# A change to a kernel

A Trainium2 kernel in Tile. Each change is traced through the code before it is run; then its result is given, and at the end why.

## The inputs

From the reference program:

~~~python
D_MODEL = 2048
BATCH = 1
SEQ = 256
DEPTH = 1
NSA_HEADS = 8
NSA_KV_GROUPS = 2
NSA_HPG = NSA_HEADS // NSA_KV_GROUPS
NSA_HEAD_DIM = 128
NSA_WIDTH = NSA_HEADS * NSA_HEAD_DIM
NSA_KV_WIDTH = NSA_KV_GROUPS * NSA_HEAD_DIM
CMP_BLOCK = 32
CMP_STRIDE = 16
CMP_HIDDEN = 256
SEL_BLOCK = 64
SEL_TOP_N = 16
SEL_FORCE = 1000.0
WINDOW = 512
NSA_QBLOCK = 32
GDN_HEADS = 8
GDN_HEAD_DIM = 128
GDN_WIDTH = GDN_HEADS * GDN_HEAD_DIM
CONV_WIDTH = 4
GDN_CHUNK = 64
REL_BUCKETS = 32
REL_MAX_DIST = 128
D_FF = 4 * D_MODEL
NORM_EPS = 1e-6
IN_SPLIT_SIZES = (NSA_WIDTH, 6 * NSA_KV_WIDTH, 3 * NSA_HEADS, 3 * GDN_WIDTH, GDN_WIDTH, GDN_HEADS, GDN_HEADS, 2 * D_MODEL)
IN_COLS = NSA_WIDTH + 6 * NSA_KV_WIDTH + 3 * NSA_HEADS + 3 * GDN_WIDTH + GDN_WIDTH + GDN_HEADS + GDN_HEADS + 2 * D_MODEL
kernel_name = 'hybrid_nsa_gdn_block'
_drawn_inputs = setup_inputs
def setup_inputs(seed: int = 0) -> dict:
    key = jax.random.key(seed)
    k = jax.random.split(key, 21)
    f32 = jnp.float32
    L = DEPTH
    def normal(kk, shape, scale):
        return jax.random.normal(kk, shape, f32) * scale
    cmp_in = CMP_BLOCK * NSA_HEAD_DIM
    dt = jnp.exp(jax.random.uniform(k[12], (L, GDN_HEADS), f32, math.log(1e-3), math.log(1e-1)))
    return {
        'x': normal(k[0], (BATCH, SEQ, D_MODEL), 1.0),
        'rel_table': normal(k[1], (REL_BUCKETS, NSA_HEADS), 0.5),
        'ln1_w': 1.0 + normal(k[2], (L, D_MODEL), 0.02),
        'w_in': normal(k[3], (L, D_MODEL, IN_COLS), D_MODEL ** -0.5),
        'cmp_pe_k': normal(k[4], (L, CMP_BLOCK, NSA_HEAD_DIM), 0.1),
        'cmp_pe_v': normal(k[5], (L, CMP_BLOCK, NSA_HEAD_DIM), 0.1),
        'cmp_w1_k': normal(k[6], (L, cmp_in, CMP_HIDDEN), cmp_in ** -0.5),
        'cmp_w2_k': normal(k[7], (L, CMP_HIDDEN, NSA_HEAD_DIM), CMP_HIDDEN ** -0.5),
        'cmp_w1_v': normal(k[8], (L, cmp_in, CMP_HIDDEN), cmp_in ** -0.5),
        'cmp_w2_v': normal(k[9], (L, CMP_HIDDEN, NSA_HEAD_DIM), CMP_HIDDEN ** -0.5),
        'conv_w': normal(k[10], (L, CONV_WIDTH, 3 * GDN_WIDTH), CONV_WIDTH ** -0.5),
        'a_log': jnp.log(jax.random.uniform(k[11], (L, GDN_HEADS), f32, 1.0, 16.0)),
        'dt_bias': dt + jnp.log(-jnp.expm1(-dt)),
        'gdn_norm_w': 1.0 + normal(k[13], (L, GDN_HEAD_DIM), 0.02),
        'w_pa': normal(k[14], (L, NSA_WIDTH, D_MODEL), NSA_WIDTH ** -0.5),
        'w_pb': normal(k[15], (L, GDN_WIDTH, D_MODEL), GDN_WIDTH ** -0.5),
        'w_o': normal(k[16], (L, D_MODEL, D_MODEL), D_MODEL ** -0.5),
        'ln2_w': 1.0 + normal(k[17], (L, D_MODEL), 0.02),
        'w_up': normal(k[18], (L, D_MODEL, D_FF), D_MODEL ** -0.5),
        'w_down': normal(k[19], (L, D_FF, D_MODEL), D_FF ** -0.5),
        'ln_f_w': 1.0 + normal(k[20], (D_MODEL,), 0.02),
    }
def setup_inputs(seed=0):
    import zlib
    import numpy as np
    out = dict(_drawn_inputs(seed))
    spreads = {}
    factors = {'ln1_w': 4.618,
     'cmp_pe_k': 23.29,
     'cmp_pe_v': 28.456,
     'gdn_norm_w': 8.0,
     'ln2_w': 12.946,
     'ln_f_w': 8.258,
     'rel_table': 3.308}
    for name, (base, spread) in spreads.items():
        noise = np.random.default_rng([zlib.crc32(name.encode()), seed]).standard_normal(out[name].shape)
        drawn = base * np.exp(spread * noise) if base else spread * noise
        out[name] = jnp.asarray(drawn.astype(out[name].dtype))
    for name, factor in factors.items():
        out[name] = (out[name] * factor).astype(out[name].dtype)
    return out
~~~

## The kernel

This version passes the check below.

~~~python
import math
from contextlib import ExitStack
import numpy as np
import concourse.bass as bass
import concourse.tile as tile
from concourse import mybir
import concourse._compat as _compat
def _warn_once_fixed(msg, *args, **kwargs):
    kwargs.pop("level", None)
_compat.warn_once_per_call_stack = _warn_once_fixed
_compat.log.warn_once_per_call_stack = _warn_once_fixed
F32 = mybir.dt.float32
FR = mybir.dt.float32r
BF = mybir.dt.bfloat16
AF = mybir.ActivationFunctionType
OP = mybir.AluOpType
AX = mybir.AxisListType
T = 256
D = 2048
KD = D // 128
H = 8
HD = 128
EPS = 1e-6
NEG = -1e30
NCMP = 15
LOOK = 6
NRAW = 6
VEC_LN, VEC_CONV, VEC_NORM, VEC_ADT, VEC_PE, VEC_W2 = 0, 48, 144, 145, 161, 225
NVEC = 737
SCALE = HD ** -0.5
class Unit:
    def __init__(self, src, gemm, evac=None, cols=2048, prep=None):
        self.src, self.gemm, self.evac, self.cols, self.prep = src, gemm, evac or {}, cols, prep
def build(tc, xt, lnv, vecs, rel, onehot, win, wsm, wc, wpab, wo, wup, wdn, out):
    nc = tc.nc
    ctx = ExitStack()
    V, S, G, PE = nc.vector, nc.scalar, nc.gpsimd, nc.tensor
    cst = ctx.enter_context(tc.tile_pool(name="cst", bufs=1))
    dram = ctx.enter_context(tc.tile_pool(name="dr", bufs=1, space=bass.MemoryType.DRAM))
    stream = ctx.enter_context(tc.tile_pool(name="stream", bufs=1))
    tmp = ctx.enter_context(tc.tile_pool(name="tmp", bufs=1))
    hold = ctx.enter_context(tc.tile_pool(name="hold", bufs=1))
    psum = ctx.enter_context(tc.tile_pool(name="psum", bufs=1, space=bass.MemoryType.PSUM))
    ctx.enter_context(tc.manual_schedule())
    def sideps(name="sp"):
        return psum.tile([128, 512], F32, name=name, tag="side", bufs=4)
    def gps(name="gp"):
        return psum.tile([128, 512], F32, name=name, tag="gemm", bufs=3)
    def act(o, i, f, **kw):
        return S.activation(o, i, f, **kw)
    raws = {}
    units = []
    blocks = []
    def load(u, q, n=2):
        un = units[u]
        w = un.cols // 4
        if q % 2 == 0:
            raws[u, q // 2] = stream.tile([128, 2 * w], F32, name="raw", tag="raw", bufs=NRAW)
        o = (q % 2) * w
        nc.sync.dma_start(out=raws[u, q // 2][:, o:o + n * w], in_=un.src[:, q * w:(q + n) * w])
    whs, wls = {}, {}
    def split(b):
        u, q = blocks[b]
        w = units[u].cols // 4
        raw = raws[u, q // 2][:, (q % 2) * w:(q % 2) * w + w]
        wh = whs[b] = stream.tile([128, w], FR, name="wh", tag="wh", bufs=LOOK + 1)
        wl = wls[b] = stream.tile([128, w], FR, name="wl", tag="wl", bufs=LOOK + 1)
        act(wh, raw, AF.Copy)
        V.tensor_tensor(wl, raw, wh.bitcast(F32), op=OP.subtract)
    lnt = cst.tile([128, 3, KD], F32, name="lnt")
    nc.scalar.dma_start(out=lnt, in_=lnv)
    xT = hold.tile([128, KD, T], F32, name="xT", tag="o32")
    ln1, ln2, lnf = lnt[:, 0], lnt[:, 1], lnt[:, 2]
    xs = hold.tile([128, KD, 2 * T], FR, name="xs", tag="xs")
    vec = cst.tile([128, NVEC], F32, name="vec")
    ident = cst.tile([128, 128], F32, name="ident")
    identb = cst.tile([128, 128], BF, name="identb")
    ones = cst.tile([128, 128], F32, name="ones")
    tri = cst.tile([128, 128], F32, name="tri")
    strict = cst.tile([128, 128], F32, name="strict")
    maskneg = cst.tile([128, 128], BF, name="maskneg")
    lmask = cst.tile([128, 2, 128], F32, name="lmask")
    bmask = cst.tile([128, 4, 32], F32, name="bmask")
    sq = cst.tile([128, 128], F32, name="sq")
    id32 = cst.tile([128, 32], F32, name="id32")
    sel = cst.tile([60, 30], F32, name="sel")
    half = cst.tile([128, 2], F32, name="half")
    mhalf = cst.tile([128, 2], F32, name="mhalf")
    cpad = [cst.tile([128, 260], F32, name=f"cpad{i}") for i in range(3)]
    pcs = [cst.tile([128, 2, 128], F32, name=f"pc{i}") for i in range(2)]
    kall = cst.tile([128, 2, 527], F32, name="kall")
    vall = cst.tile([128, 2, 2, 2, 128], F32, name="vall")
    vcp = cst.tile([128, 2, 128], F32, name="vcp")
    tabl = cst.tile([33, 8], F32, name="tabl")
    zs = cst.tile([128, T], F32, name="zs")
    R = cst.tile([128, T], F32, name="R")
    R2 = R
    sqs = cst.tile([128, T], F32, name="sqs")
    gb = cst.tile([128, 2, 40], F32, name="gb")
    gg = cst.tile([128, 2, 8], F32, name="gg")
    eG = cst.tile([128, 8], F32, name="eG")
    neG = cst.tile([128, 8], F32, name="neG")
    eR = cst.tile([128, 8], F32, name="eR")
    tvec = dram.tile([8, 512], F32, name="tvec")
    tskew = dram.tile([128, 8, 512], F32, name="tskew")
    ldr = [dram.tile([4, 32, 2, 32], F32, name=f"ldr{i}") for i in range(3)]
    G.memset(half, 0.5)
    def consts_pool():
        G.memset(ones, 1.0)
        G.memset(zs, 0.0)
        G.memset(mhalf, -0.5)
        G.affine_select(ident, ones, pattern=[[1, 128]], compare_op=OP.is_equal, fill=0.0, base=0,
                        channel_multiplier=-1)
        G.affine_select(tri, ones, pattern=[[1, 128]], compare_op=OP.is_ge, fill=0.0, base=0,
                        channel_multiplier=-1)
        G.affine_select(strict, ones, pattern=[[-1, 128]], compare_op=OP.is_gt, fill=0.0, base=0,
                        channel_multiplier=1)
        G.affine_select(maskneg, zs[:, :128], pattern=[[1, 128]], compare_op=OP.is_ge, fill=NEG, base=0,
                        channel_multiplier=-1)
        G.tensor_copy(identb, ident)
        G.memset(lmask, 0.0)
        for b in range(2):
            G.memset(lmask[64 * b + 32:64 * b + 64, 0, 64 * b:64 * b + 32], -1.0)
        G.memset(lmask[64:128, 1, 0:64], -1.0)
        G.memset(bmask, 0.0)
        for b in range(4):
            G.memset(bmask[32 * b:32 * b + 32, b, :], 1.0)
        G.tensor_tensor(id32, ident[:, 0:32], ident[:, 32:64], op=OP.add)
        for b in range(2, 4):
            G.tensor_tensor(id32, id32, ident[:, 32 * b:32 * b + 32], op=OP.add)
        for c in cpad:
            G.memset(c[:, 0:4], 0.0)
        for p in pcs:
            G.memset(p, 0.0)
        G.tensor_tensor(sel, ident[:60, 0:30], ident[:60, 30:60], op=OP.add)
    def row_stat(sq, dst, power):
        ps = sideps()
        for c in range(2):
            PE.matmul(ps[:, c * 128:(c + 1) * 128], sq[:, c * 128:(c + 1) * 128], ones, start=True, stop=True)
        col = tmp.tile([128, 2], F32, name="rc", tag="rc", bufs=2)
        V.tensor_scalar(col, ps[:, 0:256:128], 1.0 / D, EPS, op0=OP.mult, op1=OP.add)
        if power == -0.5:
            G.tensor_tensor(col, col, mhalf, op=OP.pow)
            yield
        else:
            V.reciprocal(col, col)
        dg = tmp.tile([128, 2, 128], F32, name="dg", tag="dg", bufs=1)
        for c in range(2):
            V.tensor_scalar(dg[:, c], ident, col[:, c:c + 1], None, op0=OP.mult)
        yield
        ps = sideps()
        PE.matmul(ps[:, :T], ones, dg.rearrange("p c t -> p (c t)"), start=True, stop=True)
        act(dst, ps[:, :T], AF.Copy)
    tasks = []
    def spawn(gen):
        tasks.append(gen)
    def start(gen):
        tasks.append(gen)
        advance(gen)
    def advance(g):
        try:
            next(g)
        except StopIteration:
            tasks.remove(g)
    def wait(n):
        for _ in range(n):
            yield
    def step_tasks():
        cnt["step"] += 1
        for g in list(tasks):
            advance(g)
    def mm3(ps, wh, wl, rhs, M, first, last):
        for j, r in enumerate(rhs):
            PE.matmul(ps[:M, :], wh[:, j * M:(j + 1) * M], r, start=(first and j == 0), stop=False)
            PE.matmul(ps[:M, :T], wl[:, j * M:(j + 1) * M], r[:, :T], start=False, stop=(last and j == 3))
    def dense(rhs, M=128, nq=4, tag=None):
        st = {}
        def gemm(q, wh, wl):
            if q % nq == 0:
                st["ps"] = gps() if tag is None else psum.tile([128, 512], F32, name="gp", tag=tag, bufs=1)
            mm3(st["ps"], wh, wl, [rhs(4 * q + j) for j in range(4)], M, q % nq == 0, q % nq == nq - 1)
            return st["ps"]
        return gemm
    def xsr(k):
        return xs[:, k, :]
    def psum_add(ps, M=128):
        a = tmp.tile([128, T], F32, name="a", tag="a", bufs=2)
        act(a[:M], ps[:M, T:2 * T], AF.Copy)
        t = tmp.tile([128, T], F32, name="t", tag="t", bufs=2)
        V.tensor_tensor(t[:M], ps[:M, :T], a[:M], op=OP.add)
        return t
    pool_a2 = tc.alloc_tile_pool(name="pa2", bufs=1)
    pool_a1 = tc.alloc_tile_pool(name="pa1", bufs=1)
    PG1 = {0: 6, .5: 5, .25: 2, 1: 8, 2: 6, 8: 1}
    PG2 = {0: 4, 1: 6, 1.5: 2, 2: 4, 3: 2, 4: 1}
    def page(shape, dt=F32, name="pg", kb=1):
        return pool_a1.tile(shape, dt, name=name, tag=f"g{int(4 * kb)}", bufs=PG1[kb])
    def pagea(shape, dt=F32, name="pg", kb=1):
        return pool_a2.tile(shape, dt, name=name, tag=f"a{int(2 * kb)}", bufs=PG2[kb])
    osp = {}
    th = {}
    pp = {}
    gk, gv, gz, qt, kc, vraw = {}, {}, {}, {}, {}, {}
    cnt = {"cp": 0, "pc": 0, "at": 0, "step": 0, "last": -9, "fs": 0}
    done = set()
    def ev_gdn(h, which):
        def ev(ps):
            t = psum_add(ps)
            cp = cpad[cnt["cp"] % 3]
            cnt["cp"] += 1
            V.tensor_tensor(cp[:, 3:259], t, R, op=OP.mult)
            yield
            cw = vec[:, VEC_CONV:VEC_CONV + 96].rearrange("p (u j) -> p u j", j=4)[:, which * 8 + h, :]
            y = page([128, T], name="y")
            act(y, cp[:, 0:T], AF.Copy, scale=cw[:, 0:1])
            yield
            for j in range(1, 4):
                V.scalar_tensor_tensor(y, cp[:, j:j + T], cw[:, j:j + 1], y, op0=OP.mult, op1=OP.add)
            yield
            e = page([128, T], name="e")
            act(e, y, AF.Tanh)
            yield
            if which == 2:
                o = gv[h] = page([128, T], name="gv")
            else:
                if h not in gk:
                    gk[h] = page([128, 2, T], name="gkq", kb=2)
                o = gk[h][:, 1 - which, :]
            V.scalar_tensor_tensor(o, e, 1.0, y, op0=OP.add, op1=OP.mult)
            if which == 2:
                spawn(gdn(h))
        return ev
    def ev_z(h):
        def ev(ps):
            t = psum_add(ps)
            z = page([128, T], name="z")
            V.scalar_tensor_tensor(z, t, 0.5, R, op0=OP.mult, op1=OP.mult)
            yield
            e = page([128, T], name="ez")
            act(e, z, AF.Tanh)
            yield
            V.scalar_tensor_tensor(z, e, 1.0, z, op0=OP.add, op1=OP.mult)
            gz[h] = z
        return ev
    def ev_small(ps):
        t = psum_add(ps, 40)
        s = page([128, T], name="sm")
        V.tensor_tensor(s[:40], t[:40], R[:40], op=OP.mult)
        yield from small(s)
    def small(s):
        yield from wait(4)
        ps = sideps()
        for c in range(2):
            PE.transpose(ps[:, c * 40:(c + 1) * 40], s[:40, c * 128:(c + 1) * 128], ident[:40, :40])
        n = page([128, 2, 40], name="smn")
        V.tensor_copy(n.rearrange("p c k -> p (c k)"), ps[:, :80])
        act(gb, n, AF.Tanh, scale=0.5)
        V.tensor_scalar(gb, gb, 0.5, 0.5, op0=OP.mult, op1=OP.add)
        dtb = vec[:, VEC_ADT + 8:VEC_ADT + 16].rearrange("p (o h) -> p o h", o=1).to_broadcast([128, 2, 8])
        nal = page([128, 8], name="nal", kb=0)
        act(nal, vec[:, VEC_ADT:VEC_ADT + 8], AF.Exp)
        V.tensor_scalar(nal, nal, -1.0, None, op0=OP.mult)
        a = page([128, 2, 8], name="sa", kb=0)
        V.tensor_tensor(a, n[:, :, 24:32], dtb, op=OP.add)
        m = page([128, 6, 2, 8], name="sw")
        ab, e, y, dl, ln, ry = (m[:, i] for i in range(6))
        V.tensor_scalar(ab, a, 0.0, None, op0=OP.min)
        V.tensor_scalar(dl, a, 0.0, None, op0=OP.max)
        V.tensor_tensor(ab, ab, dl, op=OP.subtract)
        act(e, ab, AF.Exp)
        V.tensor_scalar(y, e, 1.0, None, op0=OP.add)
        act(ln, y, AF.Ln)
        V.reciprocal(ry, y)
        V.tensor_scalar(y, y, -1.0, None, op0=OP.add)
        V.tensor_tensor(e, e, y, op=OP.subtract)
        V.tensor_tensor(e, e, ry, op=OP.mult)
        V.tensor_tensor(ln, ln, e, op=OP.add)
        V.tensor_tensor(ln, ln, dl, op=OP.add)
        V.tensor_tensor(gg, ln, nal.rearrange("p (o h) -> p o h", o=1).to_broadcast([128, 2, 8]), op=OP.mult)
        yield
        yield
        yield
        yield
        ps = sideps()
        PE.matmul(ps[:, 0:8], tri, gg[:, 1, :], start=True, stop=True)
        PE.matmul(ps[:, 8:16], strict, gg[:, 0, :], start=True, stop=True)
        act(eG, ps[:, 0:8], AF.Exp)
        act(eR, ps[:, 8:16], AF.Exp)
        V.tensor_scalar(neG, eG, -1.0, None, op0=OP.mult)
        done.add("small")
    def gdn(h):
        while "small" not in done:
            yield
        def flat(t):
            return t.rearrange("p c t -> p (c t)")
        kq, vT = gk[h], gv[h]
        e1 = page([128, 2, 128], name="e1")
        for c in range(2):
            V.tensor_scalar(e1[:, c], strict, gg[:, c, h:h + 1], None, op0=OP.mult)
        yield
        pT = sideps("pT")
        for i in range(4):
            PE.transpose(pT[:, i * 128:(i + 1) * 128], kq[:, i // 2, (i % 2) * 128:(i % 2) * 128 + 128], ident)
        ss = page([128, 16], name="ss", kb=0)
        for i in range(4):
            act(sq, pT[:, i * 128:(i + 1) * 128], AF.Square, accum_out=ss[:, i:i + 1])
        kn = page([128, 128], name="kn", kb=.5)
        V.tensor_copy(kn, pT[:, 0:128])
        yield
        V.tensor_scalar(ss[:, 4:8], ss[:, 0:4], EPS, None, op0=OP.add)
        V.reciprocal(ss[:, 10:12], ss[:, 4:6])
        V.tensor_tensor(ss[:, 10:12], ss[:, 10:12], gb[:, :, 32 + h], op=OP.mult)
        V.tensor_tensor(ss[:, 12:13], ss[:, 10:11], eR[:, h:h + 1], op=OP.mult)
        V.tensor_scalar(ss[:, 6:8], ss[:, 6:8], HD * EPS, EPS, op0=OP.mult, op1=OP.add)
        G.tensor_tensor(ss[:, 8:10], ss[:, 4:6], half, op=OP.pow)
        G.tensor_scalar(kn, kn, ss[:, 12:13], None, op0=OP.mult)
        pD = sideps("pD")
        PE.matmul(pD[:, :256], identb, maskneg.rearrange("p (o t) -> p o t", o=1).to_broadcast([128, 2, 128]),
                  start=True, stop=False)
        for c in range(2):
            PE.matmul(pD[:, c * 128:(c + 1) * 128], e1[:, c], tri, start=False, stop=(c == 1))
        dec = page([128, 2, 128], name="dec")
        act(flat(dec), pD[:, :256], AF.Exp)
        yield
        pK = sideps("pK")
        for c in range(2):
            PE.matmul(pK[:, c * 256:(c + 1) * 256], kq[:, 0, c * 128:(c + 1) * 128],
                      kq[:, :, c * 128:(c + 1) * 128], start=True, stop=True)
        lq = page([128, 2, 2, 128], name="lq", kb=2)
        for c in range(2):
            V.scalar_tensor_tensor(lq[:, c], pK[:, c * 256:(c + 1) * 256].rearrange("p (a t) -> p a t", a=2),
                                   ss[:, 10 + c:11 + c],
                                   dec[:, c:c + 1, :].to_broadcast([128, 2, 128]), op0=OP.mult, op1=OP.mult)
        ld = ldr[h % 3]
        yield
        for b in range(4):
            nc.sync.dma_start(out=ld[b], in_=lq[32 * b:32 * b + 32, :, 0, 32 * b:32 * b + 32])
        pV = sideps("pV")
        for c in range(2):
            PE.transpose(pV[:, c * 128:(c + 1) * 128], vT[:, c * 128:(c + 1) * 128], ident)
        vs = page([128, 2, 128], name="vs")
        for c in range(2):
            act(vs[:, c], pV[:, c * 128:(c + 1) * 128], AF.Copy, scale=ss[:, 8 + c:9 + c])
        yield from wait(3)
        while cnt["fs"]:
            yield
        cnt["fs"] = 1
        lb = page([128, 32, 2, 32], name="lb", kb=8)
        nc.sync.dma_start(out=lb.rearrange("p j c w -> p (j c w)"),
                          in_=bass.AP(tensor=ld.tensor, offset=ld.offset, ap=[[2048, 4], [0, 32], [1, 2048]]))
        tb = page([128, 2, 32], name="tb", kb=.25)
        ft = page([128, 2, 32], name="ft", kb=.25)
        G.tensor_copy(tb, id32.rearrange("p (o w) -> p o w", o=1).to_broadcast([128, 2, 32]))
        yield from wait(4)
        for j in range(31):
            w = 31 - j
            G.tensor_tensor(ft[:, :, :w], tb[:, :, j:j + 1].to_broadcast([128, 2, w]), lb[:, j, :, j + 1:],
                            op=OP.mult)
            G.tensor_tensor(tb[:, :, j + 1:], tb[:, :, j + 1:], ft[:, :, :w], op=OP.subtract)
            if j % 2:
                yield
        cnt["fs"] = 0
        xt_ = page([128, 2, 128], name="xt")
        for c in range(2):
            G.tensor_tensor(xt_[:, c].rearrange("p (b w) -> p b w", b=4),
                            tb[:, c:c + 1, :].to_broadcast([128, 4, 32]), bmask, op=OP.mult)
        yield from wait(3)
        xm = page([128, 2, 128], name="xm")
        for lev in range(2):
            pX = sideps("pX")
            for c in range(2):
                PE.transpose(pX[:, c * 128:(c + 1) * 128], xt_[:, c], ident)
            act(flat(xm), pX[:, :256], AF.Copy)
            yield
            pA = sideps("pA")
            for c in range(2):
                PE.matmul(pA[:, c * 128:(c + 1) * 128], lq[:, c, 0, :], xm[:, c], start=True, stop=True)
            am = page([128, 2, 128], name="am")
            V.tensor_tensor(am, pA[:, :256].rearrange("p (c t) -> p c t", c=2),
                            lmask[:, lev:lev + 1, :].to_broadcast([128, 2, 128]), op=OP.mult)
            yield from wait(2)
            pB = sideps("pB")
            for c in range(2):
                PE.matmul(pB[:, c * 128:(c + 1) * 128], am[:, c], xt_[:, c], start=True, stop=True)
            V.tensor_tensor(flat(xt_), flat(xt_), pB[:, 0:256], op=OP.add)
            yield from wait(2)
        pv = sideps("pv0")
        PE.matmul(pv[:, :128], xt_[:, 0], vs[:, 0], start=True, stop=True)
        v0 = page([128, 128], name="v0", kb=.5)
        V.tensor_copy(v0, pv[:, :128])
        yield
        po = sideps("po0")
        PE.matmul(po[:, 0:128], kn, v0, start=True, stop=True)
        PE.matmul(po[:, 128:256], lq[:, 0, 1], v0, start=True, stop=True)
        st = page([128, 128], name="st", kb=.5)
        V.tensor_copy(st, po[:, 0:128])
        oo = page([128, 2, 128], name="oo")
        act(oo[:, 0], po[:, 128:256], AF.Copy)
        yield
        pq = sideps("pq")
        for a in range(2):
            PE.matmul(pq[:, a * 128:(a + 1) * 128], kq[:, a, 128:256], st, start=True, stop=True)
        V.scalar_tensor_tensor(vs[:, 1], pq[:, 0:128], neG[:, h:h + 1], vs[:, 1], op0=OP.mult, op1=OP.add)
        act(oo[:, 1], pq[:, 128:256], AF.Copy, scale=eG[:, h:h + 1])
        yield
        pv = sideps("pv1")
        PE.matmul(pv[:, :128], xt_[:, 1], vs[:, 1], start=True, stop=True)
        v1 = page([128, 128], name="v1", kb=.5)
        act(v1, pv[:, :128], AF.Copy)
        yield
        po = sideps("po1")
        PE.matmul(po[:, :128], lq[:, 1, 1], v1, start=True, stop=True)
        V.tensor_tensor(oo[:, 1], po[:, :128], oo[:, 1], op=OP.add)
        yield
        for c in range(2):
            act(sq, oo[:, c], AF.Square, accum_out=ss[:, c:c + 1])
        yield
        V.scalar_tensor_tensor(ss[:, 0:2], ss[:, 0:2], 1.0 / HD, ss[:, 6:8], op0=OP.mult, op1=OP.add)
        G.tensor_tensor(ss[:, 2:4], ss[:, 0:2], mhalf, op=OP.pow)
        yield
        for c in range(2):
            act(oo[:, c], oo[:, c], AF.Copy, scale=ss[:, 2 + c:3 + c])
        yield
        while h not in gz:
            yield
        pO = sideps("pO")
        for c in range(2):
            PE.transpose(pO[:, c * 128:(c + 1) * 128], oo[:, c], ident)
        ob = page([128, T], name="ob")
        V.scalar_tensor_tensor(ob, pO[:, :T], vec[:, VEC_NORM:VEC_NORM + 1], gz[h], op0=OP.mult, op1=OP.mult)
        yield
        o = osp["t"]
        act(o[:, 8 + h, :T], ob, AF.Copy)
        yield
        V.tensor_tensor(o[:, 8 + h, T:], ob, o[:, 8 + h, :T].bitcast(F32), op=OP.subtract)
        done.add(("gdn", h))
    def ev_k(g, w):
        def ev(ps):
            t = psum_add(ps)
            V.tensor_tensor(bass.AP(tensor=kall.tensor, offset=kall[:, g, w * 128:w * 128 + 1].offset,
                                    ap=[kall.ap[0], [271, 2], [1, 128]]),
                            t.rearrange("p (c k) -> p c k", c=2), R.rearrange("p (c k) -> p c k", c=2), op=OP.mult)
            done.add(("k", g, w))
            yield
        return ev
    def ev_v(g, w):
        def ev(ps):
            t = psum_add(ps)
            x = pagea([128, T], name="vx")
            V.tensor_tensor(x, t, R, op=OP.mult)
            yield
            yield
            p = sideps("pvt")
            for c in range(2):
                PE.transpose(p[:, c * 128:(c + 1) * 128], x[:, c * 128:(c + 1) * 128], ident)
            act(vall[:, g, w].rearrange("p c d -> p (c d)"), p[:, :256], AF.Copy)
            done.add(("v", g, w))
        return ev
    def ev_c(kind, g):
        def ev(ps):
            t = psum_add(ps)
            if kind not in kc:
                kc[kind] = pagea([128, 2, T], name="kc", kb=2)
            V.tensor_tensor(kc[kind][:, g], t, R, op=OP.mult)
            yield
        return ev
    cst_ = {}
    def cmp_prep(kind, u):
        def prep():
            s, r0 = divmod(8 * u, 16)
            f = pagea([128, 8, 2, NCMP], name="cf")
            src = kc[kind].rearrange("p g (n r) -> p g n r", r=16)[:, :, s:s + NCMP, r0:r0 + 8]
            pe = vec[:, VEC_PE + 32 * kind + 8 * u:VEC_PE + 32 * kind + 8 * u + 8]
            for g in range(2):
                V.tensor_tensor(f[:, :, g, :], src[:, g].rearrange("p n r -> p r n"),
                                pe.rearrange("p (r o) -> p r o", o=1).to_broadcast([128, 8, NCMP]), op=OP.add)
            yield
            sf = pagea([128, 8, 60], FR, name="sf", kb=2)
            f2 = f.rearrange("p r g n -> p r (g n)")
            act(sf[:, :, 0:30], f2, AF.Copy)
            yield
            V.tensor_tensor(sf[:, :, 30:60], f2, sf[:, :, 0:30].bitcast(F32), op=OP.subtract)
            cst_[kind, u] = sf
        return prep
    def cmp_gemm(kind, u):
        def gemm(q, wh, wl):
            if u == 0 and q == 0:
                cst_["ps"] = psum.tile([128, 512], F32, name="cps", tag="cmp", bufs=1)
            sf, ps = cst_[kind, u], cst_["ps"]
            for j in range(2):
                p = q * 2 + j
                first, last = (u == 0 and p == 0), (u == 3 and p == 7)
                PE.matmul(ps[:60, :T], sf[:, p, :], wh[:, j * T:(j + 1) * T], start=first, stop=False)
                PE.matmul(ps[:60, :T], sf[:, p, :], wl[:, j * T:(j + 1) * T], start=False, stop=last)
            return ps
        return gemm
    def ev_cmp(kind):
        def ev(ps):
            hc = pagea([60, T], name="hc")
            act(hc, ps[:60, :T], AF.Copy)
            yield
            p = sideps("pcs")
            for i in range(2):
                PE.matmul(p[:, 30 * i:30 * i + 30], hc[:, i * 128:(i + 1) * 128], sel, start=True, stop=True)
            w = pagea([128, 4, 60], name="gl")
            x, u, v, y = (w[:, i] for i in range(4))
            V.tensor_copy(x, p[:, :60])
            V.tensor_tensor(u, x, x, op=OP.mult)
            V.tensor_scalar(u, u, 0.044715, 1.0, op0=OP.mult, op1=OP.add)
            V.tensor_tensor(u, u, x, op=OP.mult)
            yield
            act(v, u, AF.Tanh, scale=math.sqrt(2.0 / math.pi))
            if kind:
                yp = pagea([128, 4, 128], name="yp", kb=2)
                G.memset(yp, 0.0)
            yield
            V.scalar_tensor_tensor(y, v, 1.0, x, op0=OP.add, op1=OP.mult)
            w2 = vec[:, VEC_W2 + 256 * kind:VEC_W2 + 256 * kind + 256].rearrange("p (i d) -> p i d", i=2)
            if kind == 0:
                V.tensor_scalar(y, y, 0.5, None, op0=OP.mult)
                yield
                p = sideps("pkc")
                for i in range(2):
                    PE.matmul(p[:, :30], w2[:, i, :], y[:, 30 * i:30 * i + 30], start=(i == 0), stop=(i == 1))
                V.tensor_copy(kall[:, :, 256:271], p[:, :30].rearrange("p (g n) -> p g n", g=2))
            else:
                V.tensor_scalar(yp[:, :, 0:NCMP], y.rearrange("p (a n) -> p a n", a=4), 0.5, None, op0=OP.mult)
                yield
                p = sideps("pvc")
                for g in range(2):
                    for i in range(2):
                        PE.matmul(p[:, g * 128:(g + 1) * 128], yp[:, 2 * i + g, :], w2[:, i, :],
                                  start=(i == 0), stop=(i == 1))
                act(vcp.rearrange("p g d -> p (g d)"), p[:, :256], AF.Copy)
            done.add(("cmp", kind))
        return ev
    def bias_table():
        while ("gdn", 0) not in done:
            yield
        G.memset(tabl[32:33, :], NEG)
        nc.sync.dma_start(out=tabl[:32, :], in_=rel)
        oh = pagea([33, 512], name="oh", kb=2)
        nc.sync.dma_start(out=oh, in_=onehot)
        yield from wait(4)
        p = sideps("pbt")
        PE.matmul(p[:8, :], tabl, oh, start=True, stop=True)
        tv = pagea([8, 512], name="tv", kb=2)
        V.tensor_copy(tv, p[:8, :])
        yield from wait(2)
        nc.sync.dma_start(out=tvec, in_=tv)
        yield from wait(4)
        for i in range(4):
            big = pagea([128, 2, 512], name="big", kb=4)
            nc.sync.dma_start(out=big, in_=bass.AP(tensor=tvec.tensor, offset=tvec.offset + i * 1024,
                                                   ap=[[0, 128], [512, 2], [1, 512]]))
            yield from wait(6)
            nc.sync.dma_start(out=tskew[:, 2 * i:2 * i + 2, :], in_=big)
            yield from wait(6)
        done.add("bias")
    def ev_q(h):
        def ev(ps):
            t = psum_add(ps)
            q = pagea([128, T], name="q")
            V.scalar_tensor_tensor(q, t, SCALE, R, op0=OP.mult, op1=OP.mult)
            yield
            yield from attn(h, q)
        return ev
    def attn(h, q):
        g = h // 4
        need = [("cmp", 0), ("cmp", 1), "bias", "small"] + [("k", g, w) for w in range(2)] + \
               [("v", g, w) for w in range(2)]
        while cnt["at"] >= 2 or cnt["step"] - cnt["last"] < 5 or any(n not in done for n in need):
            yield
        cnt["at"] += 1
        cnt["last"] = cnt["step"]
        tb = pagea([128, 384], name="tb", kb=1.5)
        nc.sync.dma_start(out=tb, in_=bass.AP(tensor=tskew.tensor, offset=tskew.offset + h * 512 + 127,
                                              ap=[[8 * 512 - 1, 128], [1, 384]]))
        yield
        yield
        pA, pB, pC = sideps("sA"), sideps("sB"), sideps("sC")
        PE.matmul(pA[:, :271], q[:, 0:128], kall[:, g, 0:271], start=True, stop=True)
        PE.matmul(pB[:, :271], q[:, 128:256], kall[:, g, 0:271], start=True, stop=True)
        PE.matmul(pC[:, :256], q[:, 128:256], kall[:, g, 271:527], start=True, stop=True)
        s = pagea([128, 2, 384], name="s", kb=3)
        pc = pcs[cnt["pc"] % 2]
        cnt["pc"] += 1
        for i, (p, b) in enumerate(((pA, 128), (pB, 0), (pC, 128))):
            V.tensor_tensor(s[:, :, i * 128:(i + 1) * 128], p[:, :256].rearrange("p (w k) -> p w k", w=2),
                            tb[:, b:b + 128].rearrange("p (o k) -> p o k", o=1).to_broadcast([128, 2, 128]),
                            op=OP.add)
        V.tensor_tensor(pc[:, 0, :NCMP], pA[:, 256:271], tb[:, 159:384:16], op=OP.add)
        V.tensor_tensor(pc[:, 1, :NCMP], pB[:, 256:271], tb[:, 31:256:16], op=OP.add)
        mx = pagea([128, 18], name="mx", kb=0)
        V.tensor_reduce(mx[:, 0:2], s[:, :, 0:128], axis=AX.X, op=OP.max)
        V.tensor_reduce(mx[:, 2:4], s[:, :, 128:384], axis=AX.X, op=OP.max)
        V.tensor_reduce(mx[:, 4:6], pc[:, :, :NCMP], axis=AX.X, op=OP.max)
        V.tensor_scalar(mx[:, 6:12], mx[:, 0:6], -1.0, 1e29, op0=OP.mult, op1=OP.min)
        views = [s[:, 0, 0:128], s[:, 1, 0:128], s[:, 0, 128:384], s[:, 1, 128:384], pc[:, 0, :NCMP],
                 pc[:, 1, :NCMP]]
        yield
        for i, v in enumerate(views):
            act(v, v, AF.Exp, bias=mx[:, 6 + i:7 + i], accum_out=mx[:, 12 + i:13 + i])
        yield
        yield
        yield
        V.tensor_scalar(mx[:, 12:18], mx[:, 12:18], 1e-30, None, op0=OP.max)
        V.reciprocal(mx[:, 0:6], mx[:, 12:18])
        V.tensor_tensor(mx[:, 0:4].rearrange("p (c w) -> p c w", c=2),
                        mx[:, 0:4].rearrange("p (c w) -> p c w", c=2), gb[:, :, 3 * h + 1:3 * h + 3], op=OP.mult)
        V.tensor_tensor(mx[:, 4:6], mx[:, 4:6], gb[:, :, 3 * h], op=OP.mult)
        for i, v in enumerate(views):
            V.tensor_scalar(v, v, mx[:, i:i + 1], None, op0=OP.mult)
        yield
        yield
        pt = pagea([128, 2, 512], name="pt", kb=4)
        for w in range(2):
            p = sideps("pPT")
            for i in range(3):
                PE.transpose(p[:, i * 128:(i + 1) * 128], s[:, w, i * 128:(i + 1) * 128], ident)
            PE.transpose(p[:, 384:512], pc[:, w, :], ident)
            if w:
                V.tensor_copy(pt[:, w], p)
            else:
                act(pt[:, w], p, AF.Copy)
        yield
        yield
        po = sideps("pAo")
        PE.matmul(po[:, :T], vcp[:, g], pt[:, :, 384:512], start=True, stop=False)
        for w in range(2):
            PE.matmul(po[:, :T], vall[:, g, w, 0], pt[:, w, 0:256], start=False, stop=False)
            PE.matmul(po[:, 128:T], vall[:, g, w, 1], pt[:, w, 256:384], start=False, stop=(w == 1))
        o = osp["t"]
        act(o[:, h, :T], po[:, :T], AF.Copy)
        V.tensor_tensor(o[:, h, T:], po[:, :T], o[:, h, :T].bitcast(F32), op=OP.subtract)
        done.add(("attn", h))
        cnt["at"] -= 1
    NTH = 16
    def ev_merge(br, dm):
        def ev(ps):
            t = psum_add(ps)
            V.tensor_tensor(t, t, R, op=OP.mult)
            yield
            x = th[br, dm] = pp["th"].tile([128, T], F32, name="th", tag="th", bufs=NTH)
            act(x, t, AF.Tanh, scale=0.5)
        return ev
    mt = {}
    def ev_pab(dm, hf):
        def ev(ps):
            t = psum_add(ps)
            x = th[hf, dm]
            V.scalar_tensor_tensor(x, x, 1.0, t, op0=OP.add, op1=OP.mult)
            if not hf:
                yield
            else:
                y = th[0, dm]
                V.tensor_tensor(x, x, y, op=OP.add)
                yield
                act(mt["m"][:, dm, :T], x, AF.Copy, scale=0.5)
                yield
                V.scalar_tensor_tensor(mt["m"][:, dm, T:], x, 0.5, mt["m"][:, dm, :T].bitcast(F32),
                                       op0=OP.mult, op1=OP.subtract)
        return ev
    def ev_wo(dm):
        def ev(ps):
            a = tmp.tile([128, T], F32, name="a", tag="a", bufs=2)
            act(a, ps[:, T:], AF.Copy)
            x2 = mt["x"][:, dm, :]
            V.tensor_tensor(a, a, x2, op=OP.add)
            V.tensor_tensor(x2, ps[:, :T], a, op=OP.add)
            yield
            act(mt["xs2"][:, dm, :T], x2, AF.Copy, scale=ln2[:, dm:dm + 1])
            V.scalar_tensor_tensor(mt["xs2"][:, dm, T:], x2, ln2[:, dm:dm + 1],
                                   mt["xs2"][:, dm, :T].bitcast(F32), op0=OP.mult, op1=OP.subtract)
            if dm == 0:
                G.tensor_tensor(sqs, x2, x2, op=OP.mult)
            else:
                q = tmp.tile([128, T], F32, name="q2", tag="q2", bufs=2)
                G.tensor_tensor(q, x2, x2, op=OP.mult)
                G.tensor_tensor(sqs, sqs, q, op=OP.add)
            if dm == 15:
                spawn(stat2())
        return ev
    def stat2():
        yield
        yield from row_stat(sqs, R2, -1)
    def ev_up(f):
        def ev(ps):
            t = psum_add(ps)
            V.scalar_tensor_tensor(t, t, 0.0, t, op0=OP.max, op1=OP.mult)
            yield
            hh = mt["h"][f // 16]
            act(hh[:, f % 16, :T], t, AF.Copy)
            V.tensor_tensor(hh[:, f % 16, T:], t, hh[:, f % 16, :T].bitcast(F32), op=OP.subtract)
        return ev
    def dn_units(f, dm):
        st = {}
        def gemm(j):
            def g(q, wh, wl):
                if j == 0 and q == 0:
                    st["ps"] = gps()
                mm3(st["ps"], wh, wl, [mt["h"][j][:, 4 * q + i, :] for i in range(4)], 128, j == 0 and q == 0,
                    j == 1 and q == 3)
                return st["ps"]
            return g
        u = 32 * f + 2 * dm
        return [Unit(wdn[u], gemm(0)), Unit(wdn[u + 1], gemm(1), {3: ev_dn(f, dm)})]
    def ev_dn(f, dm):
        def ev(ps):
            t = psum_add(ps)
            V.tensor_tensor(t, t, R2, op=OP.mult)
            x2 = mt["x"][:, dm, :]
            V.tensor_tensor(x2, x2, t, op=OP.add)
            yield
            if f == 1:
                if dm == 0:
                    G.tensor_tensor(sqs, x2, x2, op=OP.mult)
                else:
                    q = tmp.tile([128, T], F32, name="q2", tag="q2", bufs=2)
                    G.tensor_tensor(q, x2, x2, op=OP.mult)
                    G.tensor_tensor(sqs, sqs, q, op=OP.add)
        return ev
    WQ, WKV, WG, WZ, WM = 0, 8, 20, 44, 52
    def U(i, ev):
        return Unit(win[i], dense(xsr), {3: ev})
    def gu(h, which):
        return U(WG + which * 8 + h, ev_gdn(h, which))
    zu = [U(WZ + h, ev_z(h)) for h in range(H)]
    sm = Unit(wsm, dense(xsr, 40), {3: ev_small}, cols=640)
    kcu = [U(WKV + g, ev_c(0, g)) for g in range(2)]
    vcu = [U(WKV + 2 + g, ev_c(1, g)) for g in range(2)]
    ksu = {(g, w): U(WKV + 4 + 4 * w + g, ev_k(g, w)) for g in range(2) for w in range(2)}
    vsu = {(g, w): U(WKV + 6 + 4 * w + g, ev_v(g, w)) for g in range(2) for w in range(2)}
    qu = [U(WQ + h, ev_q(h)) for h in range(H)]
    cu = {(k, u): Unit(wc[4 * k + u], cmp_gemm(k, u), {3: ev_cmp(k)} if u == 3 else None, prep=cmp_prep(k, u))
          for k in range(2) for u in range(4)}
    mu = [[U(WM + 16 * br + dm, ev_merge(br, dm)) for br in range(2)] for dm in range(KD)]
    pu = [Unit(wpab[dm], dense(lambda k: osp["t"][:, k, :], nq=2), {1: ev_pab(dm, 0), 3: ev_pab(dm, 1)})
          for dm in range(KD)]
    g3 = [[gu(h, 1), gu(h, 0), gu(h, 2)] for h in range(H)]
    seq = []
    seq += g3[0] + [sm, kcu[0]]
    seq += g3[1] + [kcu[1], vcu[0]]
    seq += g3[2] + [vcu[1], zu[0]]
    seq += g3[3] + [ksu[0, 0], zu[1]]
    seq += g3[4] + [vsu[0, 0], zu[2]]
    seq += g3[5] + [ksu[0, 1], zu[3]]
    seq += g3[6] + [vsu[0, 1], zu[4]]
    seq += g3[7] + [ksu[1, 0], zu[5], cu[0, 0], ksu[1, 1], cu[0, 1], vsu[1, 0], cu[0, 2], vsu[1, 1], cu[0, 3], zu[6]]
    seq += [cu[1, 0], zu[7], cu[1, 1], qu[0], cu[1, 2], qu[1], cu[1, 3]] + qu[2:]
    nM = len(seq)
    NPRE = 8
    for dm in range(NPRE):
        seq += mu[dm]
    nA = len(seq)
    for dm in range(KD):
        seq.append(pu[dm])
        if dm + NPRE < KD:
            seq += mu[dm + NPRE]
    nB = len(seq)
    for dm in range(KD):
        seq.append(Unit(wo[dm], dense(lambda k: mt["m"][:, k, :]), {3: ev_wo(dm)}))
    for f in range(2):
        for t in range(32):
            seq.append(Unit(wup[32 * f + t], dense(lambda k: mt["xs2"][:, k, :]), {3: ev_up(t)}))
        for dm in range(KD):
            seq += dn_units(f, dm)
    units.extend(seq)
    NI = 3
    blocks += [(u, q) for q in range(4) for u in range(NI)]
    u = NI
    while u < len(units):
        n = 2 if units[u].prep else 1
        blocks += [(u + j, q) for q in range(4) for j in range(n)]
        u += n
    units[2].gemm = dense(xsr, tag="cmp")
    sq4 = {}
    def x_split(c):
        for k in range(4 * c, 4 * c + 4):
            act(xs[:, k, :T], xT[:, k, :], AF.Copy, scale=ln1[:, k:k + 1])
            V.scalar_tensor_tensor(xs[:, k, T:], xT[:, k, :], ln1[:, k:k + 1], xs[:, k, :T].bitcast(F32),
                                   op0=OP.mult, op1=OP.subtract)
    def x_square(c):
        x4 = xT[:, 4 * c:4 * c + 4, :]
        if c < 2:
            s2 = page([128, 2, T], name="s2", kb=2)
            s4 = pagea([128, 4, T], name="s4", kb=4)
            G.tensor_tensor(s4, x4, x4, op=OP.mult)
            G.tensor_tensor(s2, s4[:, 0:2], s4[:, 2:4], op=OP.add)
            if c == 0:
                G.tensor_tensor(sqs, s2[:, 0], s2[:, 1], op=OP.add)
            else:
                G.tensor_tensor(sqs, sqs, s2[:, 0], op=OP.add)
                G.tensor_tensor(sqs, sqs, s2[:, 1], op=OP.add)
        else:
            s4 = pagea([128, 4, T], name="s4", kb=4)
            act(s4, x4, AF.Square)
            q = page([128, T], name="q1")
            V.tensor_reduce(q, s4.rearrange("p k t -> p t k"), axis=AX.X, op=OP.add)
            V.tensor_tensor(sqs, sqs, q, op=OP.add)
    for c in range(4):
        for u in range(NI):
            load(u, c, 1)
            if u == 0:
                for k in range(4 * c, 4 * c + 4, 2 if c == 0 else 4):
                    e = k + (2 if c == 0 else 4)
                    nc.sync.dma_start(out=xT[:, k:e, :], in_=xt[:, k:e, :])
    nc.sync.dma_start(out=vec, in_=vecs)
    consts_pool()
    def split_at(b):
        if b >= len(blocks):
            return
        split(b)
        if b < 4 * NI and b % NI == 0:
            x_split(b // NI)
        if b < 4 * NI and b % NI == NI - 1:
            x_square(b // NI)
    act(eG[:, 0:2], half, AF.Tanh)
    for b in range(LOOK):
        split_at(b)
    def stat1():
        V.tensor_scalar(vec[:, VEC_CONV:VEC_CONV + 96], vec[:, VEC_CONV:VEC_CONV + 96], 0.5, None, op0=OP.mult)
        yield from row_stat(sqs, R, -0.5)
        osp["t"] = hold.tile([128, KD, 2 * T], FR, name="osp", tag="o32")
        spawn(bias_table())
        done.add("R")
    pend = []
    pool_b = None
    clock = 0.0
    loaded = 0
    halves = [(u, q) for u, q in blocks if q % 2 == 0]
    at = {x: b for b, x in enumerate(blocks)}
    lastq = [at[u, q + 1] for u, q in halves]
    halves = [x for x in halves if x[0] >= NI]
    for b, (u, q) in enumerate(blocks):
        if b == 4 * nM + 1:
            while not all(("gdn", h) in done for h in range(H)):
                print("gdn late")
                step_tasks()
            pool_a1.release()
            pp["th"] = tc.alloc_tile_pool(name="thp", bufs=1, side="right")
        if b == 4 * nA:
            while tasks:
                print("attn late")
                step_tasks()
            pool_a2.release()
            pool_b = tc.alloc_tile_pool(name="pb", bufs=1)
            mt["m"] = pool_b.tile([128, KD, 2 * T], FR, name="m", tag="m32")
        if b == 4 * nB:
            mt["xs2"] = hold.tile([128, KD, 2 * T], FR, name="xs2", tag="xs")
        if b == 4 * (nB + 16):
            mt["h"] = [hold.tile([128, KD, 2 * T], FR, name="hA", tag="o32"),
                       pool_b.tile([128, KD, 2 * T], FR, name="hB", tag="m32")]
        while loaded < len(halves) and lastq[max(0, loaded + 2 * NI - NRAW)] < b + LOOK:
            load(*halves[loaded])
            loaded += 1
        if "R" in done:
            for f, ps in pend:
                start(f(ps))
            pend = []
        if b == 4 * nB:
            pp["th"].release()
            pool_x = tc.alloc_tile_pool(name="px", bufs=1, side="right")
            mt["x"] = pool_x.tile([128, KD, T], F32, name="x2")
            for c in range(4):
                nc.gpsimd.dma_start(out=mt["x"][:, 4 * c:4 * c + 4, :], in_=xt[:, 4 * c:4 * c + 4, :])
        split_at(b + LOOK)
        if b + 10 < len(blocks):
            un = units[blocks[b + 10][0]]
            if un.prep and blocks[b + 10][1] == 0:
                spawn(un.prep())
        un = units[u]
        ps = un.gemm(q, whs.pop(b), wls.pop(b))
        if b == 4 * NI - 2:
            spawn(stat1())
        if q in un.evac:
            pend.append((un.evac[q], ps))
        clock += 0.44 if un.prep else 1.3
        if clock >= 1.2:
            clock = 0.0
            step_tasks()
    for f, ps in pend:
        start(f(ps))
    while tasks:
        step_tasks()
    for _ in row_stat(sqs, R, -0.5):
        pass
    x2 = mt["x"]
    for dm in range(KD):
        V.scalar_tensor_tensor(x2[:, dm, :], x2[:, dm, :], lnf[:, dm:dm + 1], R, op0=OP.mult, op1=OP.mult)
        if dm % 4 == 3:
            nc.sync.dma_start(out=out[:, dm - 3:dm + 1, :], in_=x2[:, dm - 3:dm + 1, :])
    pool_x.release()
    pool_b.release()
    ctx.close()
def _bucket_onehot():
    d = 255 - np.arange(512)
    n = np.maximum(d, 0)
    nf = np.maximum(n, 1).astype(np.float32)
    large = 16 + (np.log(nf / np.float32(16)) / np.float32(math.log(8)) * np.float32(16)).astype(np.int32)
    large = np.minimum(large, 31)
    b = np.where(n < 16, n, large)
    oh = np.zeros((33, 512), np.float32)
    oh[b[d >= 0], np.nonzero(d >= 0)[0]] = 1.0
    oh[32, d < 0] = 1.0
    return oh
def _units(w):
    k, n = w.shape
    return np.ascontiguousarray(w.reshape(k // 128, 128, n // 128, 128).transpose(2, 1, 0, 3)).reshape(
        n // 128, 128, k)
def _layout(inp):
    f = {k: np.asarray(v) for k, v in inp.items()}
    w_in = f["w_in"][0]
    a = {}
    a["xt"] = np.ascontiguousarray(f["x"][0].T.reshape(KD, 128, T).transpose(1, 0, 2))
    ln = np.stack([f["ln1_w"][0], f["ln2_w"][0], f["ln_f_w"]])
    a["lnv"] = np.ascontiguousarray(ln.reshape(3, KD, 128).transpose(2, 0, 1))
    v = np.zeros((128, NVEC), np.float32)
    v[:, VEC_CONV:VEC_CONV + 96] = f["conv_w"][0].reshape(4, 24, 128).transpose(2, 1, 0).reshape(128, 96)
    v[:, VEC_NORM] = f["gdn_norm_w"][0]
    v[:, VEC_ADT:VEC_ADT + 8] = f["a_log"][0][None]
    v[:, VEC_ADT + 8:VEC_ADT + 16] = f["dt_bias"][0][None]
    for i, s in enumerate("kv"):
        v[:, VEC_PE + 32 * i:VEC_PE + 32 * i + 32] = f["cmp_pe_" + s][0].T
        v[:, VEC_W2 + 256 * i:VEC_W2 + 256 * i + 256] = \
            f["cmp_w2_" + s][0].reshape(2, 128, 128).transpose(1, 0, 2).reshape(128, 256)
    a["vecs"] = v
    a["rel"] = np.ascontiguousarray(f["rel_table"])
    a["onehot"] = _bucket_onehot()
    big = np.concatenate([w_in[:, 0:2560], w_in[:, 2584:6680], w_in[:, 6696:10792]], axis=1)
    a["win"] = _units(big)
    s = np.concatenate([w_in[:, 2560:2584], w_in[:, 6680:6696]], axis=1)
    a["wsm"] = np.ascontiguousarray(s.reshape(KD, 128, 40).transpose(1, 0, 2)).reshape(128, 640)
    a["wc"] = np.concatenate([
        np.ascontiguousarray(f["cmp_w1_" + s][0].reshape(4, 8, 128, 256).transpose(0, 2, 1, 3)).reshape(4, 128, 2048)
        for s in "kv"])
    a["wpab"] = _units(np.concatenate([f["w_pa"][0], f["w_pb"][0]], axis=0))
    a["wo"] = _units(f["w_o"][0])
    a["wup"] = _units(f["w_up"][0])
    wd = _units(f["w_down"][0])
    a["wdn"] = np.ascontiguousarray(wd.reshape(KD, 128, 2, 2, 2048).transpose(2, 0, 3, 1, 4)).reshape(64, 128, 2048)
    return a
_NAMES = ["xt", "lnv", "vecs", "rel", "onehot", "win", "wsm", "wc", "wpab", "wo", "wup", "wdn"]
def kernel(**inputs):
    import concourse.bacc as _bacc
    from concourse.bass_utils import run_bass_kernel_spmd as _run
    arrays = _layout(inputs)
    nc = _bacc.Bacc("TRN2", target_bir_lowering=False, num_devices=1)
    args = [nc.dram_tensor(f"in_{n}_dram", arrays[n].shape, mybir.dt.from_np(arrays[n].dtype),
                           kind="ExternalInput").ap() for n in _NAMES]
    args.append(nc.dram_tensor("out_dram", (128, KD, T), F32, kind="ExternalOutput").ap())
    with tile.TileContext(nc) as tc:
        build(tc, *args)
    r = _run(nc, [{f"in_{n}_dram": arrays[n] for n in _NAMES}], core_ids=[0])
    got = np.asarray(r.results[0]["out_dram"])
    return np.ascontiguousarray(got.transpose(1, 0, 2).reshape(D, T).T)[None]
~~~

## The check

Each version is built for the chip and then run in the instruction-level simulator with its race detector on. The run must end, and the outputs must be finite and agree with the reference within bounds. A version can fail by a data race, a semaphore race, a deadlock, NaN or inf, wrong values, a read of memory that it has not written, or a refusal by the build. The simulator fills memory that was never written with NaN and refuses most reads of bytes that still belong to an earlier tile. Tile gives a tile its slot at its first write; tiles of one tag take their slots in the order in which the code first writes them, while other ready work may be reordered; a deadlock over slots is found when the kernel is built.

## Change 1, to the kernel above

~~~diff
--- before.py
+++ after.py
@@ -611,8 +611,7 @@
         V.tensor_tensor(mx[:, 4:6], mx[:, 4:6], gb[:, :, 3 * h], op=OP.mult)
         for i, v in enumerate(views):
             V.tensor_scalar(v, v, mx[:, i:i + 1], None, op0=OP.mult)
-        yield
-        yield
+        yield from wait(3)
         pt = pagea([128, 2, 512], name="pt", kb=4)
         for w in range(2):
             p = sideps("pPT")
@@ -623,8 +622,7 @@
                 V.tensor_copy(pt[:, w], p)
             else:
                 act(pt[:, w], p, AF.Copy)
-        yield
-        yield
+        yield from wait(3)
         po = sideps("pAo")
         PE.matmul(po[:, :T], vcp[:, g], pt[:, :, 384:512], start=True, stop=False)
         for w in range(2):
@@ -739,7 +737,7 @@
           for dm in range(KD)]
     g3 = [[gu(h, 1), gu(h, 0), gu(h, 2)] for h in range(H)]
     seq = []
-    seq += g3[0] + [sm, kcu[0]]
+    seq += g3[0] + [kcu[0], sm]
     seq += g3[1] + [kcu[1], vcu[0]]
     seq += g3[2] + [vcu[1], zu[0]]
     seq += g3[3] + [ksu[0, 0], zu[1]]
~~~

### Trace

1. The diff, in order.
   - `attn`, first hunk: two yields before `pt` become `wait(3)`. This touches tag `a8` (`pt`, 1 slot) and the length of each attention task.
   - `attn`, second hunk: two yields before `po` become `wait(3)`. This touches the life of `pt`, the release of `cnt["at"]`, and the waiting `q` tiles in tag `a2`.
   - `seq`: `kcu[0]` and `sm` swap, becoming units 3 and 4. This moves the time when `done.add("small")` runs, and with it every `gdn` task.

2. `attn` and `pt`: can two `pt` tiles be live with `PG2[4]` = 1? `pt` now lives 3 steps, and starts are held apart by `cnt["step"] - cnt["last"] < 5`. Task shapes are equal, so the second `pt` is first written at least 5 steps after the first, when the first is already read. That closes. A task now lasts 12 steps instead of 10. Later finishes are absorbed by `while tasks` before `pool_a2.release()`. The backlog of `q` grows; it is not counted further here.

3. The new time base. Outside `prep` units `clock += 1.3` gives one `step_tasks()` per block, so step number equals b. `stat1` is spawned at b = 10 and adds `"R"` at step 12. The first three evacuations start at b = 13. They write their outputs at step 16, where `spawn(gdn(h))` puts `gdn(0)` in the list.

4. `sm` before the swap: blocks 12 to 15, started at b = 16. `wait(4)` takes it to step 19, and four more yields to step 23. `small` stood ahead of `gdn(0)` in `tasks`, so `gdn(0)` wrote `e1` at step 23. After the swap: blocks 16 to 19, start at b = 20, done at step 27. `gdn(0)` is now ahead of it in the list, so it sees `"small"` at step 28, 5 steps later.

5. `gdn(h)` with `e1` at t: `lq` is written at t+3, and the `cnt["fs"]` test comes at t+7. With the lock taken at s, the wait and the 15 yields of the loop lead to `cnt["fs"] = 0` at s+19. The two levels end at s+30, `v0` is written at s+32, and `po` reads `lq[:, 0, 1]` at s+33. `pq` reads `kq` at s+34, and `po1` reads `lq[:, 1, 1]` at s+36. Before, s = 30 for head 0; now s = 35. The next head locks at max(s+19, t+7): head 1 at 54, head 2 at 73.

6. Tag `g8` holds `gkq` and `lq`, with `PG1[2]` = 6 slots; `s2` is already spent. Does the delay fit? First writes after the swap:
   - `gk[0]` 16, `gk[1]` 27, `gk[2]` 47
   - `lq` of heads 0, 1, 2 at 31, 39, 59
   - `gk[3]`: unit 15, blocks 60 to 63, started at b = 64, written at step 67.

   Last reads for head 0: `gk[0]` at 35+34 = 69 and `lq` at 71. Heads 1 and 2 end at 88 and later. At step 67 all six earlier tiles still have readers further on, and `gk[3]` is the seventh.

7. Is the count consistent with the passing order? There, head 0 ended at 64 and 66, just before step 67. The tag peaked at 6, for instance at step 59 with `gk` 0 to 2 and `lq` 0 to 2. The old order therefore just fitted.

8. Can the seventh write simply be delayed? The build runs under `tc.manual_schedule()`, so the write `V.scalar_tensor_tensor(o, e, 1.0, y, ...)` sits in V's stream at step 67. The Trainium skill's PSUM page calls VectorE's queue strict FIFO. Release of `gk[0]` needs `pq` at step 69, whose operand `st` comes from `V.tensor_copy(st, po[:, 0:128])` at step 68, behind the blocked write on V. That is a cycle: the write needs a slot, the slot needs `pq`, and `pq` needs a later V instruction.

9. Other effects of the swap: `kc` is written once earlier, in a 4-slot tag, which is harmless. `gb` and `gg` are still written before `gdn` reads them, by the `"small"` flag. Neither matters beside step 8.

10. Weighing: the attention waits keep `pt` within its slot. The swap pushes head 0 by 5 steps, so the seventh `g8` tile is demanded while six are held. The forecast is a slot deadlock found at build, with the remaining doubt in how strictly manual scheduling keeps the traced order.

Verdict before the run: it deadlocks (chance of passing: 7 in 100).

### Result

The version deadlocked.

~~~text
DeadlockException: Deadlock detected!
Tile gkq_1652 (needed by I-1653, InstTensorScalarPtr from kernel.py::229) is waiting for a slot of tag 'g8' of pool 'pa1' (bufs=6); all of that tag's slots are held by gkq_1183, gkq_538, gkq_737, lq_1014, lq_1459, lq_835.
Tile raw_1711 (needed by I-1712, InstDMACopy from kernel.py::60) is waiting for a slot of tag 'raw' (without tag= or offset=, a tile's tag is its name) of pool 'stream' (bufs=6); all of that tag's slots are held by raw_1404, raw_1462, raw_1520, raw_1563, raw_1612, raw_1654.
If the tiles on a line above must be live at the same time, raise bufs= for their tag or give some of them another tag.
  line 950, in kernel: with tile.TileContext(nc) as tc:
~~~

## Trying a fix

Steps 6 and 8 found this: six `g8` slots, three `gkq` and three `lq` tiles, face the next `gkq`, gkq_1652. The `seq` swap makes `small` late. With PG1[2] nearly filling SBUF already, trimming five steps from `small` restores `gdn` timing and keeps the swap.

~~~diff
--- before.py
+++ after.py
@@ -249,5 +249,4 @@
         yield from small(s)
     def small(s):
-        yield from wait(4)
         ps = sideps()
         for c in range(2):
@@ -278,5 +277,4 @@
         V.tensor_tensor(ln, ln, dl, op=OP.add)
         V.tensor_tensor(gg, ln, nal.rearrange("p (o h) -> p o h", o=1).to_broadcast([128, 2, 8]), op=OP.mult)
-        yield
         yield
         yield
~~~

`ev_small` starts at b = 20, so three yields set `"small"` at step 22. `gdn(0)`, ahead in the list, writes `e1` at step 23 as in the passing order, and head 0 ends its `g8` reads before step 67. At step 20 `g4` holds few tiles. The longer attention tasks leave at most five `q` tiles in six `a2` slots, and `s` and `pt` still fit. The remaining doubt is a miscounted step. Chance of passing: 90 in 100.

The patched version passed the check.

The check confirms that the patched version passes; it was not run on a chip. For the check, the patch cures the fault and keeps both the swap and the longer attention waits. It gives up five steps of slack around the V and PE work in `small`. In the text of the fix, "With PG1[2] nearly filling SBUF already" is false: six 2 KiB slots take 12 KiB; all the pools together nearly fill it. Restoring `[sm, kcu[0]]` is another repair, untested here.

## Why change 1 failed

The deciding rule is a slot wait inside a kept program order: under `tc.manual_schedule()` V cannot pass the blocked write to reach the later copy on which a release of the slot depends. The message names the write, its tag and the six holders; that the write stands ahead of the copy on V is read from the code and `tc.manual_schedule()`. Before the change only timing protected these lines: `"small"` was set early enough that head 0's last `g8` reads, at 64 and 66, came before the seventh write at 67. The added attention waits play no part.

On a chip. The build stops while the instructions are being ordered, so no program exists and nothing reaches a chip.

The trace in hindsight. The forecast was right. Step 6 decided it, with step 8 closing the cycle. Recounted, the steps 23, 27 and 28, the lock at 35, the reads at 69 and 71, the write at 67, and 64 and 66 in the passing order all hold.

The doubt left in step 10, how strictly the traced order is kept, is settled by the deadlock. Step 2 left the `q` backlog uncounted; the patched version keeps the 12-step attention task and passes, which shows that the backlog fits.

To carry over. When a unit that raises a flag such as `"small"` moves in `seq` under `tc.manual_schedule()`, recount the steps at which waiting tasks last read their tiles against the first write of the next tile of the same tag; here the old order freed a `g8` slot only three steps before the seventh write.
